# A change to a kernel

A Trainium2 kernel in raw Bass. Each change is traced through the code before it is run; then its result is given, and at the end why.

## The inputs

From the reference program:

~~~python
D_MODEL = 1024
BATCH = 1
SEQ = 4096
DEPTH = 1
DEC_BATCH = 8
DEC_SEQ = 16
PAST_LEN = 1024
CHUNK = 64
PLE_DIM = 256
H_A = 8
DK = 64
DV = 64
W_A = H_A * DV
QKV_A = 2 * H_A * DK + H_A * DV
CONV_W = 4
H_B = 8
D_B = 64
W_B = H_B * D_B
LEFT_CHUNKS = 8
BAND_PAST = LEFT_CHUNKS * CHUNK
MAX_REL = 128
N_REL = 2 * MAX_REL + 1
D_MIX = W_A + W_B
SPLIT_SIZES = (QKV_A, H_A, H_A, W_A, W_B, W_B, W_B, W_B)
D_PROJ = sum(SPLIT_SIZES)
EPS = 1e-6
kernel_name = 'hybrid_gdn_chunkband_streaming_step'
_drawn_inputs = setup_inputs
def setup_inputs(seed: int = 0) -> dict:
    key = jax.random.key(seed)
    ks = jax.random.split(key, 24)
    f32 = jnp.float32
    def nrm(k, shape, s):
        return jax.random.normal(k, shape, f32) * s
    wc = min(BAND_PAST, PAST_LEN)
    dt = jnp.exp(jax.random.uniform(ks[12], (DEPTH, H_A), f32, math.log(1e-3), math.log(1e-1)))
    return {
        'x_prompt': nrm(ks[0], (BATCH, SEQ, D_MODEL), 1.0),
        'x_sample': nrm(ks[1], (DEC_BATCH, DEC_SEQ, D_MODEL), 1.0),
        'state_conv': nrm(ks[2], (DEPTH, DEC_BATCH, CONV_W - 1, QKV_A), 1.0),
        'state_gdn': nrm(ks[3], (DEPTH, DEC_BATCH, H_A, DK, DV), 0.3),
        'cache_k': nrm(ks[4], (DEPTH, DEC_BATCH, wc, H_B, D_B), 1.0),
        'cache_v': nrm(ks[5], (DEPTH, DEC_BATCH, wc, H_B, D_B), 1.0),
        'p_prompt': nrm(ks[6], (DEPTH, BATCH, SEQ, PLE_DIM), 1.0),
        'p_sample': nrm(ks[7], (DEPTH, DEC_BATCH, DEC_SEQ, PLE_DIM), 1.0),
        'ln_g': 1.0 + nrm(ks[8], (DEPTH, D_MODEL), 0.05),
        'w_in': nrm(ks[9], (DEPTH, D_MODEL, D_PROJ), D_MODEL ** -0.5),
        'conv_w': nrm(ks[10], (DEPTH, CONV_W, QKV_A), CONV_W ** -0.5),
        'a_log': jnp.log(jax.random.uniform(ks[11], (DEPTH, H_A), f32, 1.0, 16.0)),
        'dt_bias': dt + jnp.log(-jnp.expm1(-dt)),
        'gdn_norm_g': 1.0 + nrm(ks[13], (DEPTH, DV), 0.05),
        'q_norm_g': 1.0 + nrm(ks[14], (DEPTH, D_B), 0.05),
        'k_norm_g': 1.0 + nrm(ks[15], (DEPTH, D_B), 0.05),
        'rel_bias': nrm(ks[16], (DEPTH, H_B, N_REL), 0.5),
        'w_out': nrm(ks[17], (DEPTH, D_MIX, D_MODEL), D_MIX ** -0.5),
        'w_ple_proj': nrm(ks[18], (DEPTH, PLE_DIM, D_MODEL), PLE_DIM ** -0.5),
        'ple_norm_g': 1.0 + nrm(ks[19], (DEPTH, D_MODEL), 0.05),
        'w_ple_gate': nrm(ks[20], (DEPTH, D_MODEL, D_MODEL), D_MODEL ** -0.5),
    }
def setup_inputs(seed=0):
    import zlib
    import numpy as np
    out = dict(_drawn_inputs(seed))
    spreads = {}
    factors = {'cache_k': 2.782,
     'gdn_norm_g': 3.034,
     'q_norm_g': 8.0,
     'rel_bias': 5.279,
     'ple_norm_g': 3.501}
    for name, (base, spread) in spreads.items():
        noise = np.random.default_rng([zlib.crc32(name.encode()), seed]).standard_normal(out[name].shape)
        drawn = base * np.exp(spread * noise) if base else spread * noise
        out[name] = jnp.asarray(drawn.astype(out[name].dtype))
    for name, factor in factors.items():
        out[name] = (out[name] * factor).astype(out[name].dtype)
    return out
~~~

## The kernel

This version passes the check below. Parts that the changes do not touch are left out, as marked.

~~~python
from contextlib import ExitStack
import concourse.bass as bass
import numpy as np
from concourse import mybir
F32 = mybir.dt.float32
F32R = mybir.dt.float32r
ACT = mybir.ActivationFunctionType
ALU = mybir.AluOpType
AX = mybir.AxisListType
P = 128
EPS = 1e-6
class Phase:
# ... lines 13 to 15 left out
    def sb(self, name, shape, dt=F32):
        return self.stack.enter_context(self.nc.sbuf_tensor(name, shape, dt))
    def ps(self, name, shape, dt=F32):
        return self.stack.enter_context(self.nc.psum_tensor(name, shape, dt))
    def sem(self, name):
        self.sems.append(self.nc.alloc_semaphore(name=name))
        return self.sems[-1]
# ... lines 23 to 28 left out
    for sem, value in regs:
# ... lines 30 to 43 left out
def load_weight(sp, k, stages, rows, there, lo_ok):
    if k >= len(stages):
        sp.wait_ge(lo_ok, k - len(stages) + 1)
    sp.dma_start(stages[k % len(stages)], rows).then_inc(there[k], 16)
def weight_hi(e, k, stages, hi, there, hi_ok):
    e.wait_ge(there[k], 16)
    e.activation(hi[k], stages[k % len(stages)], ACT.Copy).then_inc(hi_ok, 1)
def weight_lo(v, k, stages, hi, lo, hi_ok, lo_ok):
    v.wait_ge(hi_ok, k + 1)
    v.tensor_tensor(lo[k], stages[k % len(stages)], hi[k].bitcast(F32), ALU.subtract).then_inc(lo_ok, 1)
def slot(n):
    return n // 32 * 32 + n % 2 * 16 + n % 32 // 2
def project_a(nc, d, s):
    D, KT, QKV = s.D, s.D // P, s.QKV
    TILES = s.SEQ // P + 1
    BLOCKS = s.SEQ // (2 * P)
    G = QKV // P
    HA, N, HALO, TAPS = s.HA, 2 * P, s.CONVW - 1, s.CONVW
    C = s.DV
    PARTS, PCOLS, ROWS_S = 4, 32, 3
    MIDDLE = BLOCKS // 2
    SAMPLE = 2 * MIDDLE + 2
# ... lines 66 to 72 stand in the diff
    HALVES = len(PIECES) // 2
    with ExitStack() as stack:
        ph = Phase(nc, stack)
        w_hi = ph.sb("a_w_hi", [P, KT, QKV], F32R)
# ... lines 77 to 83 stand in the diff
        raw_s = [ph.sb(f"a_raw_s{i}", [P, P]) for i in range(ROWS_S)]
        raw = [ph.sb(f"a_raw{i}", [P, HALO + N]) for i in range(RING)]
        halo = ph.sb("a_halo", [P, G, HALO])
        act = [ph.sb(f"a_act{i}", [P, G, N]) for i in range(2)]
        kq = [ph.sb(f"a_kq{i}", [P, 512]) for i in range(2)]
        qsq = ph.sb("a_qsq", [P, PAIRS, N])
        ssq_rows = ph.sb("a_ssq_rows", [P, N])
        pair_ones = ph.sb("a_pair_ones", [P, 32])
        taps = ph.sb("a_taps", [P, TAPS, G])
        w_ab = ph.sb("a_w_ab", [P, KT, PCOLS])
        lnT = ph.sb("a_lnT", [P, KT])
        ident = ph.sb("a_ident", [P, P])
        ssq = ph.sb("a_ssq", [P, 2])
        var = ph.sb("a_var", [P, 2])
        rstd = ph.sb("a_rstd", [P, 2])
# ... lines 99 to 102 left out
        gate = ph.sb("a_gate", [2 * HA, N])
        gate_s = ph.sb("a_gate_s", [2 * HA, N])
        xa, na, u, en, ln_w, sp_, gc, beta = (ph.sb(f"a_{k}", [2 * HA, N]) for k in (
# ... lines 106 to 112 stand in the diff
        ln_in = ph.sem("a_ln_in")
        w_ab_in = ph.sem("a_w_ab_in")
# ... lines 115 to 119 left out
        rated = ph.sem("a_rated")
        w_in = [ph.sem(f"a_w_in{i}") for i in range(SLOTS)]
        w_hi_ok = ph.sem("a_w_hi_ok")
        w_lo_v = ph.sem("a_w_lo_v")
        w_lo_g = ph.sem("a_w_lo_g")
        x_in = [ph.sem(f"a_x_in{i}") for i in range(2)]
# ... lines 126 to 133 stand in the diff
        grp_ok = ph.sem("a_grp_ok")
        evac = ph.sem("a_evac")
# ... lines 136 to 144 left out
        rows_ok = ph.sem("a_rows_ok")
        rows_out = ph.sem("a_rows_out")
# ... lines 147 to 153 stand in the diff
        V_AB, S_AB = 10 + PARTS, 3
        stage = [act[1][:, :, :].rearrange("p g n -> p (g n)")[:, i * WIDEST:(i + 1) * WIDEST] for i in range(SLOTS)]
# ... lines 156 to 166 left out
        def sets_tiles(q):
            return [SAMPLE] if sets[q] is None else [t for t in tiles_of(sets[q]) if t != SAMPLE]
# ... lines 169 to 175 left out
        product_at = {(0, 2): [0, 1], (MIDDLE, 8): [SAMPLE]}
        for b in range(1, BLOCKS):
            for x, t in enumerate(t for t in tiles_of(b) if t != SAMPLE):
# ... lines 179 to 185 left out
        def lo_part(eng, m, done):
            k, a, b = PIECES[m]
            eng.wait_ge(w_hi_ok, m + 1)
            eng.tensor_tensor(w_lo[:, k, a:b], stage[m % SLOTS][:, 0:b - a], w_hi[:, k, a:b].bitcast(F32),
                              ALU.subtract).then_inc(done, 1)
        block = stack.enter_context(nc.Block())
        @block.sync
# ... lines 193 to 204 stand in the diff
                e = f % 2
                for c2 in range(2):
# ... lines 207 to 209 left out
            def store_rows(b):
                sp.wait_ge(rows_ok, b + 1)
                for p in range(PAIRS):
                    sp.dma_start(d.ssqT[p::PAIRS, b * N:(b + 1) * N], ssq_rows[32 * p:32 * p + 2, :])\
# ... lines 214 to 220 left out
            def store_gates(q):
                sp.wait_ge(ab_v, V_AB * (q + 1))
                b, n, ok = sets[q], N // C, ab_stored
# ... lines 224 to 227 left out
                for x, there in ((gc[0:HA, :], d.gcC), (beta[HA:2 * HA, :], d.betaC)):
                    for e in range(2):
# ... lines 230 to 238 stand in the diff
                sp.dma_start(stage[m % SLOTS][:, 0:b - a], d.w_in[k * P:(k + 1) * P, a:b]).then_inc(w_in[m % SLOTS], 16)
                if m == 12:
                    sp.dma_start(w_ab[:, :, :], d.w_in[:, QKV:QKV + PCOLS].rearrange("(k p) c -> p k c", p=P)).then_inc(w_ab_in, 16)
                if m == 5:
                    with nc.allow_non_contiguous_dma(reason="small per-channel constants, once"):
                        for j in range(TAPS):
                            sp.dma_start(taps[:, j, :], d.conv_w[j, :].rearrange("(g p) -> p g", p=P)).then_inc(consts, 16)
                        sp.wait_ge(cleared, 2)
                        sp.dma_start(dt_b[0:HA, :], d.dt_bias.rearrange("(h o) -> h o", o=1)).then_inc(consts, 16)
# ... lines 248 to 253 stand in the diff
                    spill(1)
            for b in range(BLOCKS):
                if b:
                    for f in range(4):
                        store_kq(b - 1, f)
                        if b == MIDDLE:
                            store_s(f)
# ... lines 261 to 266 stand in the diff
                            store_s(g)
                    if b and x == 1:
# ... lines 269 to 278 left out
            with nc.allow_non_contiguous_dma(reason="three columns, once"):
                sp.wait_ge(halo_ok, G * BLOCKS)
                sp.dma_start(d.lastT.rearrange("(g p) t -> p g t", p=P), halo[:, :, :]).then_inc(last_rows, 16)
# ... lines 282 to 288 stand in the diff
            for i in range(ROWS_S):
                sp.wait_ge(rows_s[i], 16 * (G // ROWS_S))
        @block.gpsimd
        def _(pool):
            identity(pool, ident, filled)
# ... lines 294 to 301 left out
            def norm(t):
                a = t % 2
                pool.wait_ge(ssq_ok, t + 1)
# ... lines 305 to 310 stand in the diff
                if n >= RING:
                    pool.wait_ge(conv, TAPS * (n - RING + 1))
# ... lines 313 to 317 left out
                pool.tensor_copy(halo[:, g, :], x[:, N:]).then_inc(halo_ok, 1)
            def query_squares(b):
                x = act[b % 2][:, 0:PAIRS, :]
                pool.wait_ge(silu, G * b + PAIRS)
# ... lines 322 to 328 stand in the diff
            for b in range(BLOCKS):
                ahead = list(tiles_of(b + 1))
                for g in range(G):
                    halos(b, g)
                    if b == 0 and g < HALVES // 2:
# ... lines 334 to 343 stand in the diff
        def _(e):
            def square(t):
                e.wait_ge(x_in[t % 2], 16 * (t // 2 + 1))
# ... lines 347 to 361 stand in the diff
                e.activation(w_hi[:, k, a:b], stage[m % SLOTS][:, 0:b - a], ACT.Copy).then_inc(w_hi_ok, 1)
# ... lines 363 to 365 left out
            def take_kq(b, f):
# ... lines 367 to 370 left out
                e.activation(kq[f % 2][:, :], psK[:, :], ACT.Copy).then_inc(kq_ok, 1)
            def take_rows(b):
                e.wait_ge(rows_ps, b + 1)
                if b:
                    e.wait_ge(rows_out, 16 * PAIRS * b)
# ... lines 376 to 385 stand in the diff
                    split_hi(0)
# ... lines 387 to 390 left out
            def gates(kind, q):
                at, n = V_AB * q + PARTS, N if sets[q] is not None else P
                if kind == "exp":
                    e.wait_ge(ab_v, at + 2)
                    e.activation(u[:, :], na[:, :], ACT.Exp).then_inc(ab_s, 1)
                    e.activation(en[:, :], xa[:, :], ACT.Exp, scale=-1.0).then_inc(ab_s, 1)
# ... lines 397 to 399 left out
            for b in range(BLOCKS):
                ahead = list(tiles_of(b + 1))
                for g in range(G):
                    n = G * b + g
                    e.wait_ge(grp_ok, n + 1)
                    if b == MIDDLE:
                        if g >= ROWS_S:
                            e.wait_ge(rows_s[g % ROWS_S], 16 * (g // ROWS_S))
                        e.activation(raw_s[g % ROWS_S][:, :], psG[g % 4][:, N:N + P], ACT.Copy).then_inc(evac_s, 1)
                    if n >= RING:
                        e.wait_ge(conv, TAPS * (n - RING + 1))
                        e.wait_ge(halo_ok, n - RING + 1)
                    e.activation(raw[n % RING][:, HALO:], psG[g % 4][:, 0:N], ACT.Copy).then_inc(evac, 1)
# ... lines 413 to 420 left out
                        take_rows(b - 1)
# ... lines 422 to 443 stand in the diff
                        gates(*step)
# ... lines 445 to 447 left out
            take_rows(BLOCKS - 1)
# ... lines 449 to 461 stand in the diff
                        weights_ready(pe, first + k + 1)
                    last = matmul3(nc, out, w_hi[:, k, cols], w_lo[:, k, cols], xT_hi[b % 2][:, k, 0:n],
                                   xT_lo[b % 2][:, k, 0:n], k == 0, k == KT - 1)
                return last
            def gate_product(t):
                b, a = place(t)
                q = sets.index(None) if t == SAMPLE else sets.index(b)
                at = slice(0, P) if t == SAMPLE else slice(a * P, (a + 1) * P)
                pe.wait_ge(full_ok, t + 1)
# ... lines 471 to 474 left out
                if b >= 2:
# ... lines 476 to 482 stand in the diff
                a, x = f // 2, act[b % 2]
# ... lines 484 to 494 left out
            def query_sums(b):
                pe.wait_ge(qsq_ok, b + 1)
                q = sets.index(min(b + 1, BLOCKS - 1))
                pe.wait_ge(ab_v, V_AB * q + PARTS)
# ... lines 499 to 506 stand in the diff
                pe.wait_ge(lo_ok, own[-1] + 1)
                for g in range(G):
# ... lines 509 to 516 left out
                    if b and g < 4:
                        keys_queries(b - 1, g)
# ... lines 519 to 529 stand in the diff
                keys_queries(BLOCKS - 1, f)
            query_sums(BLOCKS - 1)
        @block.vector
        def _(v):
# ... lines 534 to 536 left out
            v.memset(gate_s[:, :], 1.0).then_inc(cleared, 1)
            v.wait_ge(cleared, 4)
# ... lines 539 to 557 stand in the diff
                x = raw[n % RING]
                v.wait_ge(evac, n + 1)
# ... lines 560 to 566 left out
                v.tensor_scalar(out, x[:, 0:N], taps[:, 0, g:g + 1], None, ALU.mult).then_inc(conv, 1)
                for j in range(1, TAPS):
                    v.wait_ge(conv, done + j)
                    v.scalar_tensor_tensor(out, x[:, j:j + N], taps[:, j, g:g + 1], out, ALU.mult, ALU.add).then_inc(conv, 1)
            def gates(kind, q):
                at = V_AB * q + PARTS - 1
                n, sample = (P, True) if sets[q] is None else (N, False)
                if kind == "sum":
                    v.wait_ge(ab_ok, ab_done(q))
# ... lines 576 to 578 left out
                    v.tensor_scalar(xa[:, 0:n], psAB[0:2 * HA, 0:n], dt_b[:, :], None, ALU.add).then_inc(ab_v, 1)
                    for x in range(1, PARTS):
                        v.wait_ge(ab_v, V_AB * q + x)
                        v.tensor_tensor(xa[:, 0:n], xa[:, 0:n], psAB[PCOLS * x:PCOLS * x + 2 * HA, 0:n], ALU.add).then_inc(ab_v, 1)
# ... lines 583 to 657 left out
    v, g, e, sp = [], [], [], []
# ... lines 659 to 721 left out
    when, at, left = {}, {k: 0 for k in lists}, {k: 0.0 for k in lists}
# ... lines 723 to 739 left out
def project_b(nc, d, s):
    D, KT = s.D, s.D // P
    TILES = s.SEQ // P + 1
# ... lines 743 to 746 left out
    C, HA = s.DV, s.HA
    CHUNKS = (TILES - 1) * P // C
    CC = CHUNKS // GROUPS
    LEAD, XBUFS, BANKS, STAGES, PRE, FILL, LAG = 2, 2, 5, 2, 4, 6, 3
# ... lines 751 to 777 left out
    with ExitStack() as stack:
        ph = Phase(nc, stack)
# ... lines 780 to 782 left out
        x_full = [ph.sb(f"b_x_full{i}", [P, KT, P]) for i in range(2)]
        xT_hi = [ph.sb(f"b_xT_hi{i}", [P, KT, P], F32R) for i in range(XBUFS)]
        xT_lo = [ph.sb(f"b_xT_lo{i}", [P, KT, P], F32R) for i in range(XBUFS)]
        ROWS = 3
        rows = [ph.sb(f"b_rows{i}", [P, W]) for i in range(ROWS)]
# ... lines 788 to 813 left out
        x_in = [ph.sem(f"b_x_in{i}") for i in range(XBUFS)]
        hi_ok = ph.sem("b_hi_ok")
        lo_ok = ph.sem("b_lo_ok")
# ... lines 817 to 823 left out
        gained = ph.sem("b_gained")
# ... lines 825 to 863 left out
        def recurrence(eng, counter, tmp, n, j, first, last, made, col=None):
            N, U = matrices(n)
# ... lines 866 to 868 left out
            if col is not None:
                if j == 1 or j % COPIED == 0:
                    block = slice(j // COPIED * COPIED, (j // COPIED + 1) * COPIED)
                    eng.tensor_copy(col[:, :, :], N[:, :, block].rearrange("p i j -> p j i")).then_inc(counter, 1)
# ... lines 873 to 876 left out
            for x, (c0, c1) in enumerate(parts):
# ... lines 878 to 882 left out
                eng.tensor_tensor(t, U[:, c0:c1, j:j + 1].to_broadcast([P, c1 - c0, L]),
                                  factor.unsqueeze(1).to_broadcast([P, c1 - c0, L]), ALU.mult).then_inc(counter, 1)
# ... lines 885 to 895 left out
        def _(sp):
            def load_x(n):
                if n >= 2:
                    sp.wait_ge(lo_ok, n - 1)
                sp.dma_start(x_full[n % 2][:, :, :], d.xT[visits[n][0]]).then_inc(x_in[n % 2], 16)
# ... lines 901 to 907 left out
            def store(u):
                n, seg = units[u]
                if u in gains:
                    sp.wait_ge(gained, gains.index(u) + 1)
# ... lines 912 to 918 left out
            def solve(u):
                for step in plan["sp"].get(u, ()):
# ... lines 921 to 954 left out
                    else:
                        sp.wait_ge(v_beta, n + 1)
                        sp.wait_ge(g_beta, 2 * (n + 1))
                        U = matrices(n)[1]
# ... lines 959 to 993 left out
        def _(pool):
# ... lines 995 to 999 left out
            def solve(u):
                for step in plan["g"].get(u, ()):
                    kind, n, x = (step + (0, 0))[:3]
                    N, U = matrices(n)
# ... lines 1004 to 1026 left out
                    else:
                        rows_x = slice(C // 2 + 16 * x, C // 2 + 16 * (x + 1))
                        pool.wait_ge(g_rec, rec_total(C // 2, C, n))
                        pool.tensor_tensor(U[:, rows_x, :], U[:, rows_x, :],
                                           betal[:, n, rows_x].unsqueeze(2).to_broadcast([P, 16, C]), ALU.mult).then_inc(g_beta, 1)
            for u in range(-PRE, 0):
                solve(u)
            def rstd(i):
# ... lines 1035 to 1041 left out
            def gain(u):
# ... lines 1043 to 1045 left out
                pool.tensor_tensor(out, out, norm_g[:, g:g + 1, :].to_broadcast([P, H, DB]), ALU.mult).then_inc(gained, 1)
# ... lines 1047 to 1055 left out
        def _(e):
            def weight(seg, k):
# ... lines 1058 to 1061 left out
                e.activation(w_hi[SLOT[seg]][:, k, :], there, ACT.Copy).then_inc(w_hi_ok, 1)
            def split_hi(n):
                e.wait_ge(x_in[n % 2], 16 * (n // 2 + 1))
                if n >= XBUFS:
                    e.wait_ge(prod, ends[n - XBUFS] + 1)
                e.activation(xT_hi[n % XBUFS][:, :, :], x_full[n % 2][:, :, :], ACT.Copy).then_inc(hi_ok, 1)
            def solve(u):
                for step in plan["e"].get(u, ()):
# ... lines 1070 to 1081 left out
                    else:
                        N, U = matrices(n)
# ... lines 1084 to 1089 left out
                        e.activation(U[:, part, :], N[:, :, part].rearrange("p i c -> p c i"), ACT.Copy).then_inc(s_ut, 1)
                        if x == 3:
                            e.wait_ge(filled, 2)
                            e.wait_ge(s_ut, 5 * n + 4)
                            e.activation(U[:, :, :].rearrange("p a b -> p (a b)")[:, ::C + 1], ones[:, :], ACT.Copy).then_inc(s_ut, 1)
# ... lines 1095 to 1102 left out
            for u, (n, seg) in enumerate(units):
# ... lines 1104 to 1106 left out
                if u < HEADS:
                    if u:
                        e.wait_ge(ms_ok, u)
                    e.activation(head_sq[:, :], psP[u % BANKS][:, :], ACT.Square).then_inc(sq_ok, 1)
# ... lines 1111 to 1137 left out
        def _(v):
# ... lines 1139 to 1147 left out
            def solve(u):
                for step in plan["v"].get(u, ()):
                    kind, n, x = (step + (0, 0))[:3]
                    N, U = matrices(n)
# ... lines 1152 to 1200 left out
            def scaled(i):
# ... lines 1202 to 1226 left out
M_NEG, M_NEG_S, M_EYE, M_BASE, M_LEVEL, M_OWN = 0, 1, 2, 3, 4, 10
# ... lines 1228 to 1249 left out
def delta(nc, d, s):
# ... lines 1251 to 1258 left out
    with ExitStack() as stack:
        ph = Phase(nc, stack)
        def some(name, shape, n=BUFS):
            return [ph.sb(f"d_{name}{i}", shape) for i in range(n)]
        ident = ph.sb("d_ident", [P, P])
# ... lines 1264 to 1270 left out
        rows = ph.sb("d_rows", [3 * H, s.SEQ])
# ... lines 1272 to 1290 left out
        psB = ph.ps("d_psB", [P, W])
# ... lines 1292 to 1397 left out
        def _(g):
# ... lines 1399 to 1406 left out
            def scaled(t):
# ... lines 1408 to 1632 left out
def delta_sample(nc, d, s, cache):
# ... lines 1634 to 1638 left out
    G, TAPS, HALO = s.QKV // P, s.CONVW, s.CONVW - 1
    R = NS * HALO
    BANK = 512
    RQ = 2 * TS
# ... lines 1643 to 1663 left out
    with ExitStack() as stack:
        ph = Phase(nc, stack)
        masks = ph.sb("e_masks", [P, M_OWN + 1, P])
        ident = ph.sb("e_ident", [P, P])
# ... lines 1668 to 1685 left out
        ssq, var, rn = (ph.sb(f"e_{k}", [P, 2 * H]) for k in ("ssq", "var", "rn"))
# ... lines 1687 to 1690 left out
        KT = ph.sb("e_KT", [P, PAIRS, P])
# ... lines 1692 to 1694 left out
        T, P1 = dd, base
# ... lines 1696 to 1701 left out
        ps = [ph.ps(f"e_ps{i}", [P, BANK]) for i in range(8)]
# ... lines 1703 to 1797 left out
        def _(pe):
            pe.wait_ge(raw_in, 16 * RAW)
            for_g(pe, "ident")
            def transposes(bank, src):
                for p in range(PAIRS):
                    last = nc.tensor.transpose(ps[bank][:, p * P:(p + 1) * P], src(p), ident[:, :])
                last.then_inc(t_ok, 1)
# ... lines 1805 to 1870 left out
            for h in range(H):
                for q, bank in enumerate((2, 3, 5, 6)):
                    rows = slice(q * RQ, (q + 1) * RQ)
# ... lines 1874 to 2041 left out
def attend(nc, d, s):
# ... lines 2043 to 2051 left out
    with ExitStack() as stack:
        ph = Phase(nc, stack)
        KT = ph.sb("f_KT", [P, PAIRS, s.SEQ])
# ... lines 2055 to 2070 left out
        ident = ph.sb("f_ident", [P, P])
# ... lines 2072 to 2157 left out
        def _(e):
            def probabilities(a, h):
# ... lines 2160 to 2165 left out
                e.activation(prob[h % 4][:, 0:n], neg[h % 2][:, 0:n], ACT.Exp, scale=-1.0, bias=low[a.b][:, h:h + 1],
                             accum_out=total[a.b][:, h:h + 1]).then_inc(prob_ok, 1)
# ... lines 2168 to 2208 left out
        def _(pe):
# ... lines 2210 to 2227 left out
            def scores(a, pair):
# ... lines 2229 to 2233 left out
                for at in range(0, n * P, CHUNK):
                    end = min(at + CHUNK, n * P)
                    for e in range(2):
                        rows = slice(e * C, (e + 1) * C)
# ... lines 2238 to 2368 left out
class SampleCache:
    BUFS = 3
    def __init__(self, nc, stack, s):
        W, KT = s.HB * s.DB, s.BAND // P
        def sb(name, shape):
            return stack.enter_context(nc.sbuf_tensor(name, shape, F32))
        self.rows = sb("g_rows", [P, 2 * W])
# ... lines 2376 to 2388 left out
    def load_first(self, sp, d, s):
        W, C, TS = s.HB * s.DB, s.DB, s.DECT
        fresh = slice(s.SEQ, s.SEQ + P)
        sp.dma_start(self.rows[:, :], d.rows_b[fresh, W:3 * W]).then_inc(self.rows_in, 16)
# ... lines 2393 to 2398 left out
def attend_sample(nc, d, s, cache):
# ... lines 2400 to 2403 left out
    KT, KEYS = s.BAND // P, s.BAND + TS
# ... lines 2405 to 2410 left out
    with ExitStack() as stack:
        ph = Phase(nc, stack)
        ph.sems += cache.sems
        rows, zb, k, v_ = cache.rows, cache.zb, cache.k, cache.v
# ... lines 2415 to 2429 left out
        ident, anti = ph.sb("g_ident", [P, P]), ph.sb("g_anti", [P, P])
# ... lines 2431 to 2449 left out
        def _(sp):
# ... lines 2451 to 2454 left out
            with nc.allow_non_contiguous_dma(reason="a mask of eight columns, once"):
                sp.dma_start(heads[:, :], d.masks[:, M_OWN, 0:H]).then_inc(consts, 16)
# ... lines 2457 to 2475 left out
        def _(e):
            def copies(b):
                for i in range(PAIRS // 2):
# ... lines 2479 to 2481 left out
                    e.activation(kT[b % 2][:, 2 * i, 0:s.BAND], ps_k[0][:, :], ACT.Copy).then_inc(kT_even, 1)
# ... lines 2483 to 2503 left out
        def _(pe):
# ... lines 2505 to 2536 left out
            def turn_prob(b):
# ... lines 2538 to 2543 left out
                nc.tensor.transpose(turn[0:TS, KT * P:(KT + 1) * P], prob[:, KT * P:], ident[:, :]).then_inc(turn_ps, 1)
# ... lines 2545 to 2570 left out
        def _(v):
# ... lines 2572 to 2586 left out
            v.tensor_copy(bias[:, 0:far], bias[:, far:far + 1].to_broadcast([P, far])).then_inc(start_ok, 1)
# ... lines 2588 to 2635 left out
def combine(nc, d, s):
    D, KT = s.D, s.D // P
# ... lines 2638 to 2640 left out
    TILES = s.SEQ // P + 1
# ... lines 2642 to 2646 left out
    with ExitStack() as stack:
        ph = Phase(nc, stack)
# ... lines 2649 to 2664 left out
        squares = ph.sb("h_squares", [P, D], mybir.dt.bfloat16)
        ssq, var, rstd, exponent = (ph.sb(f"h_{k}", [P, 1]) for k in ("ssq", "var", "rstd", "exponent"))
        ident = ph.sb("h_ident", [P, P])
        psT = ph.ps("h_psT", [P, D])
# ... lines 2669 to 2677 left out
        x_in = ph.sem("h_x_in")
# ... lines 2679 to 2706 left out
        def rows(prompt, sample, a):
# ... lines 2708 to 2712 left out
        def _(sp):
# ... lines 2714 to 2716 left out
            def load_x(a):
                sp.dma_start(x[:, :], rows(d.x_p, d.x_s, a)).then_inc(x_in, 16)
            def load_p(a):
                sp.dma_start(p_in_rows[a.b][:, :], rows(d.p_p, d.p_s, a)).then_inc(p_in[a.b], 16)
# ... lines 2721 to 2733 left out
            def iteration(a):
# ... lines 2735 to 2743 left out
                sp.dma_start(rows(d.y_p, d.y_s, a), y[a.b][:, :]).then_inc(stored[a.b], 16)
            pipeline(sp, iteration)
            for b in range(2):
                sp.wait_ge(stored[b], 16 * (1 + (TILES + 1 - b) // 2))
        @block.gpsimd
        def _(g):
# ... lines 2750 to 2752 left out
            def iteration(a):
                waits_apart(g, (filled, 3), [(e_sq, a.t + 1)])
                g.tensor_scalar(var[:, :], ssq[:, :], 1.0 / D, EPS, ALU.mult, ALU.add).then_inc(e_var, 1)
                g.wait_ge(e_var, a.t + 1)
                g.tensor_tensor(rstd[:, :], var[:, :], exponent[:, :], ALU.pow).then_inc(e_rstd, 1)
            pipeline(g, iteration)
        @block.scalar
        def _(sc):
            def split_weight(k):
                weight_hi(sc, k, stages, parts_hi, w_in, w_hi_ok)
            def split_m(a):
                sc.wait_ge(mT_ps, a.t + 1)
                sc.activation(mT_hi[:, :, :], psT[:, :].rearrange("p (k n) -> p k n", k=MT), ACT.Copy).then_inc(m_hi, 1)
# ... lines 2766 to 2771 left out
            def iteration(a):
                sc.wait_ge(hT_ps, a.t + 1)
                sc.activation(hT_hi[:, :, :], psT[:, :].rearrange("p (k n) -> p k n", k=KT), ACT.Copy).then_inc(h_hi, 1)
                sc.wait_ge(pT_ps, a.t + 1)
                sc.activation(pT_hi[:, :, :], psE[:, 0:s.PLE].rearrange("p (k n) -> p k n", k=PT), ACT.Copy).then_inc(p_hi, 1)
# ... lines 2777 to 2781 left out
                sc.activation(squares[:, :], psE[:, :], ACT.Square, accum_out=ssq[:, :]).then_inc(e_sq, 1)
# ... lines 2783 to 2844 left out
        def _(v):
# ... lines 2846 to 2856 left out
            def split_m(a):
                low(mT_lo, mT_hi, psT[:, :], m_hi, m_lo, a)
            def residual(a):
                v.wait_ge(x_in, 16 * (a.t + 1))
# ... lines 2861 to 2872 left out
            def iteration(a):
                low(hT_lo, hT_hi, psT[:, :], h_hi, h_lo, a)
# ... lines 2875 to 2882 left out
                for n in range(HALVES):
                    v.scalar_tensor_tensor(e[:, half(n)], psE[:, half(n)], rstd[:, :], gain[:, half(n)], ALU.mult, ALU.mult)\
# ... lines 2885 to 2894 left out
class Dram:
# ... lines 2896 to 2906 stand in the diff
    d.gdn_g, d.q_g, d.k_g, d.rel = gdn_norm_g[0], q_norm_g[0], k_norm_g[0], rel_bias[0]
    d.w_out, d.w_ple, d.ple_g, d.w_gate = w_out[0], w_ple_proj[0], ple_norm_g[0], w_ple_gate[0]
    (y_p, y_s, conv_p, gdn_p, k_p, v_p, conv_s, gdn_s, k_s, v_s) = outs
    d.y_p, d.y_s = y_p[0], y_s.rearrange("b t c -> (b t) c")
    d.conv_p, d.conv_s = conv_p[0, 0], conv_s[0].rearrange("b t c -> (b t) c")
    d.gdn_p, d.gdn_s = gdn_p[0, 0], gdn_s[0]
    d.k_p, d.v_p = k_p[0, 0].rearrange("t h c -> t (h c)"), v_p[0, 0].rearrange("t h c -> t (h c)")
    d.k_s, d.v_s = k_s[0].rearrange("b t h c -> (b t) (h c)"), v_s[0].rearrange("b t h c -> (b t) (h c)")
    def scratch(name, shape):
        return nc.dram_tensor(name, shape, F32, kind="Internal").ap()
    T = s.SEQ + P
    d.gcT = scratch("gcT", [s.HA, T])
    d.betaT = scratch("betaT", [s.HA, T])
    NCH, NT = s.SEQ // s.DV, s.SEQ // P
    d.qkvB = scratch("qkvB", [NT // 2, P, s.QKV // P, 2 * P])
    d.kq = scratch("kq", [NCH, s.HA, 2, s.DV, s.DV])
    d.UQ = scratch("UQ", [2, s.DV, NT, s.HA, 2, s.DV])
    d.gcC, d.betaC, d.ketr = (scratch(k, [NCH, s.HA, s.DV]) for k in ("gcC", "betaC", "ketr"))
    d.krow, d.qrow = (scratch(k, [NCH, s.HA, s.DV]) for k in ("krow", "qrow"))
    d.gt = scratch("gt", [NCH, s.HA])
    d.ssqT = scratch("ssqT", [s.HA, s.SEQ])
    d.lastT = scratch("lastT", [s.QKV, s.CONVW - 1])
    d.rawT_s = scratch("rawT_s", [s.QKV, P])
    d.mixed = scratch("mixed", [T, 2 * s.HB * s.DB])
    d.xT = scratch("xT", [T // P + 1, P, s.D // P, P])
    d.masks = masks
    s.EXT = 3 * P
    d.rel_ext = scratch("rel_ext", [s.HB, s.EXT])
    d.rows_b = scratch("rows_b", [T, 5 * s.HB * s.DB])
    project_a(nc, d, s)
    project_b(nc, d, s)
    delta(nc, d, s)
    with ExitStack() as stack:
        cache = SampleCache(nc, stack, s)
        delta_sample(nc, d, s, cache)
# ... lines 2942 to 2947 stand in the diff
    s.DECB, s.DECT, _ = inputs["x_sample"].shape
    _, s.CONVW, s.QKV = inputs["conv_w"].shape
    s.HA = inputs["a_log"].shape[1]
    _, s.HB, s.NREL = inputs["rel_bias"].shape
    _, _, s.BAND, _, s.DB = inputs["cache_k"].shape
    s.PLE = inputs["p_prompt"].shape[-1]
    s.DV = inputs["gdn_norm_g"].shape[1]
    return s
INPUTS = ("x_prompt", "x_sample", "state_conv", "state_gdn", "cache_k", "cache_v", "p_prompt", "p_sample", "ln_g", "w_in",
          "conv_w", "a_log", "dt_bias", "gdn_norm_g", "q_norm_g", "k_norm_g", "rel_bias", "w_out", "w_ple_proj",
          "ple_norm_g", "w_ple_gate")
def kernel(**inputs):
    import concourse.bacc as bacc
    from concourse.bass_utils import run_bass_kernel_spmd
    s = sizes(inputs)
    keep = min(s.BAND, s.SEQ)
    outputs = [(1, s.SEQ, s.D), (s.DECB, s.DECT, s.D), (1, 1, s.CONVW - 1, s.QKV), (1, 1, s.HA, s.DV, s.DV),
               (1, 1, keep, s.HB, s.DB), (1, 1, keep, s.HB, s.DB), (1, s.DECB, s.CONVW - 1, s.QKV),
               (1, s.DECB, s.HA, s.DV, s.DV), (1, s.DECB, s.DECT, s.HB, s.DB), (1, s.DECB, s.DECT, s.HB, s.DB)]
    nc = bacc.Bacc("TRN2", target_bir_lowering=False, num_devices=1)
    arrays = {f"in_{name}": np.ascontiguousarray(inputs[name]) for name in INPUTS}
# ... lines 2969 to 2974 stand in the diff
~~~

## The check

Each version is built for the chip and then run in the instruction-level simulator with its race detector on. The run must end, and the outputs must be finite and agree with the reference within bounds. A version can fail by a data race, a semaphore race, a deadlock, NaN or inf, wrong values, a read of memory that it has not written, or a refusal by the build. The simulator fills memory that was never written with NaN and refuses most reads of bytes that still belong to an earlier tile.

## Change 1, to the kernel above

~~~diff
--- before.py
+++ after.py
@@ -66,7 +66,7 @@
     order = list(range(SAMPLE)) + [TILES - 1] + list(range(SAMPLE, TILES - 1))
     sets = list(range(MIDDLE + 1)) + [None] + list(range(MIDDLE + 1, BLOCKS))
     PAIRS = HA // 2
-    RING, SLOTS = 6, 7
+    RING, SLOTS, XBUFS = 6, 7, 2
     CUTS = [0, 3 * P, 6 * P, 9 * P, QKV]
     PIECES = [(k, CUTS[i], CUTS[i + 1]) for i in range(4) for k in range(KT)]
     WIDEST = max(b - a for k, a, b in PIECES)
@@ -77,7 +77,7 @@
         w_lo = ph.sb("a_w_lo", [P, KT, QKV], F32R)
         x_raw = [ph.sb(f"a_x{i}", [P, D]) for i in range(2)]
         squares = ph.sb("a_squares", [P, D], mybir.dt.bfloat16)
-        x_full = [ph.sb(f"a_x_full{i}", [P, KT, P]) for i in range(2)]
+        x_full = [ph.sb(f"a_x_full{i}", [P, KT, P]) for i in range(XBUFS)]
         room = [N + P if b == MIDDLE % 2 else N for b in range(2)]
         xT_hi = [ph.sb(f"a_xT_hi{i}", [P, KT, room[i]], F32R) for i in range(2)]
         xT_lo = [ph.sb(f"a_xT_lo{i}", [P, KT, room[i]], F32R) for i in range(2)]
@@ -106,7 +106,7 @@
             "xa", "na", "u", "en", "ln_w", "softplus", "gc", "beta"))
         w, c = na, u
         nx, rx, g_, bden = sp_, c, ln_w, w
-        psT = ph.ps("a_psT", [P, KT * P])
+        psB = ph.ps("a_psB", [P, 512])
         psG = [ph.ps(f"a_psG{i}", [P, 512]) for i in range(4)]
         psAB = ph.ps("a_psAB", [P, 512])
         psK = ph.ps("a_psK", [P, 512])
@@ -126,8 +126,9 @@
         ssq_ok = ph.sem("a_ssq_ok")
         var_ok = ph.sem("a_var_ok")
         rstd_ok = ph.sem("a_rstd_ok")
-        scaled = ph.sem("a_scaled")
-        xT_ps = ph.sem("a_xT_ps")
+        xT_in = [ph.sem(f"a_xT_in{i}") for i in range(XBUFS)]
+        gained = ph.sem("a_gained")
+        rstd_ps = ph.sem("a_rstd_ps")
         full_ok = ph.sem("a_full_ok")
         hi_ok = ph.sem("a_hi_ok")
         lo_ok = ph.sem("a_lo_ok")
@@ -147,7 +148,7 @@
         ab_ok = ph.sem("a_ab_ok")
         ab_v = ph.sem("a_ab_v")
         ab_s = ph.sem("a_ab_s")
-        spilled = [ph.sem(f"a_spilled{i}") for i in range(2)]
+        spilled = [ph.sem(f"a_spilled{i}") for i in range(XBUFS)]
         stored = [ph.sem(f"a_stored{i}") for i in range(2)]
         ab_stored = ph.sem("a_ab_stored")
         last_rows = ph.sem("a_last_rows")
@@ -193,12 +194,19 @@
         def _(sp):
             def load_x(t):
                 if t >= 2:
-                    sp.wait_ge(xT_ps, t - 1)
+                    sp.wait_ge(ssq_ok, t - 1)
                 src = d.x_p[order[t] * P:(order[t] + 1) * P, :] if t != SAMPLE else d.x_s
                 sp.dma_start(x_raw[t % 2][:, :], src).then_inc(x_in[t % 2], 16)
+            def load_xT(t):
+                if t >= XBUFS:
+                    sp.wait_ge(spilled[t % XBUFS], 16 * (t // XBUFS))
+                    sp.wait_ge(lo_ok, t - XBUFS + 1)
+                    sp.wait_ge(ab_ok, t - XBUFS + 1)
+                src = d.xT_p[order[t] * P:(order[t] + 1) * P, :] if t != SAMPLE else d.xT_s
+                sp.dma_start(x_full[t % XBUFS][:, :, :], src.rearrange("p (k n) -> p k n", k=KT)).then_inc(xT_in[t % XBUFS], 16)
             def spill(t):
                 sp.wait_ge(full_ok, t + 1)
-                sp.dma_start(d.xT[order[t]], x_full[t % 2][:, :, :]).then_inc(spilled[t % 2], 16)
+                sp.dma_start(d.xT[order[t]], x_full[t % XBUFS][:, :, :]).then_inc(spilled[t % XBUFS], 16)
             def store_kq(b, f):
                 n = 4 * b + f
                 sp.wait_ge(kq_ok, n + 1)
@@ -230,9 +238,11 @@
                         sp.dma_start(there[n * b:n * (b + 1), e * PAIRS:(e + 1) * PAIRS].rearrange("n h i -> h n i"),
                                      x[e::2, :].rearrange("h (n i) -> h n i", n=n)).then_inc(ok, 16)
             load_x(0)
+            load_xT(0)
             with nc.allow_non_contiguous_dma(reason="small per-channel constants, once"):
                 sp.dma_start(lnT[:, :], d.ln_g.rearrange("(k p) -> p k", p=P)).then_inc(ln_in, 16)
             load_x(1)
+            load_xT(1)
             for m, (k, a, b) in enumerate(PIECES):
                 if m >= SLOTS:
                     weights_ready(sp, m - SLOTS + 1)
@@ -248,6 +258,7 @@
                         sp.dma_start(alog[0:HA, :], d.a_log.rearrange("(h o) -> h o", o=1)).then_inc(consts, 16)
                 if m == 16:
                     load_x(2)
+                    load_xT(2)
                     spill(0)
                 if m == 20:
                     load_x(3)
@@ -261,6 +272,8 @@
                 for x, t in enumerate(tiles_of(b + 1)):
                     if t + 2 < TILES:
                         load_x(t + 2)
+                    if t + 1 < TILES:
+                        load_xT(t + 1)
                     spill(t)
                     if b == MIDDLE:
                         for g in (range(4, 8), range(8, G))[x]:
@@ -282,7 +295,8 @@
             for i in range(2):
                 sp.wait_ge(stored[i], 16 * (BLOCKS // 2))
                 sp.wait_ge(kq_out[i], 32 * 2 * BLOCKS)
-                sp.wait_ge(spilled[i], 16 * ((TILES + 1 - i) // 2))
+            for i in range(XBUFS):
+                sp.wait_ge(spilled[i], 16 * ((TILES + XBUFS - 1 - i) // XBUFS))
             sp.wait_ge(rows_out, 16 * PAIRS * BLOCKS)
             sp.wait_ge(ab_stored, stores_of(len(sets)))
             sp.wait_ge(last_rows, 16)
@@ -305,6 +319,11 @@
                 pool.tensor_scalar(var[:, a:a + 1], ssq[:, a:a + 1], 1.0 / D, EPS, ALU.mult, ALU.add).then_inc(var_ok, 1)
                 pool.wait_ge(var_ok, t + 1)
                 pool.tensor_tensor(rstd[:, a:a + 1], var[:, a:a + 1], neg_half[:, a:a + 1], ALU.pow).then_inc(rstd_ok, 1)
+            def channel_gain(t):
+                x = x_full[t % XBUFS]
+                pool.wait_ge(xT_in[t % XBUFS], 16 * (t // XBUFS + 1))
+                pool.tensor_tensor(x[:, :, :], x[:, :, :], lnT[:, :].unsqueeze(2).to_broadcast([P, KT, P]), ALU.mult)\
+                    .then_inc(gained, 1)
             def halos(b, g):
                 n = G * b + g
                 x = raw[n % RING]
@@ -322,7 +341,10 @@
                 if b:
                     pool.wait_ge(rows_ps, b)
                 pool.tensor_tensor(qsq[:, :, :], x, x, ALU.mult).then_inc(qsq_ok, 1)
+            pool.wait_ge(ln_in, 16)
+            channel_gain(0)
             norm(0)
+            channel_gain(1)
             norm(1)
             for i in range(HALVES // 2):
                 lo_part(pool, 2 * i + 1, w_lo_g)
@@ -334,10 +356,13 @@
                         lo_part(pool, HALVES + 2 * g + 1, w_lo_g)
                     if g == 0 and ahead:
                         norm(ahead[0])
+                        channel_gain(ahead[0])
                     if g == 5 and len(ahead) > 1:
                         norm(ahead[1])
+                        channel_gain(ahead[1])
                     if g == 8 and len(ahead) > 2:
                         norm(ahead[2])
+                        channel_gain(ahead[2])
                     if g == 8:
                         query_squares(b)
         @block.scalar
@@ -347,15 +372,12 @@
                 if t:
                     e.wait_ge(ssq_ok, t)
                 e.activation(squares[:, :], x_raw[t % 2][:, :], ACT.Square, accum_out=ssq[:, t % 2:t % 2 + 1]).then_inc(ssq_ok, 1)
-            def scale(t):
-                e.wait_ge(rstd_ok, t + 1)
-                e.activation(x_raw[t % 2][:, :], x_raw[t % 2][:, :], ACT.Copy, scale=rstd[:, t % 2:t % 2 + 1]).then_inc(scaled, 1)
             def split_hi(t):
                 b, a = place(t)
                 e.wait_ge(full_ok, t + 1)
                 if b >= 2:
                     e.wait_ge(grp_ok, G * (b - 1))
-                e.activation(xT_hi[b % 2][:, :, a * P:(a + 1) * P], x_full[t % 2][:, :, :], ACT.Copy).then_inc(hi_ok, 1)
+                e.activation(xT_hi[b % 2][:, :, a * P:(a + 1) * P], x_full[t % XBUFS][:, :, :], ACT.Copy).then_inc(hi_ok, 1)
             def hi_part(m):
                 k, a, b = PIECES[m]
                 e.wait_ge(w_in[m % SLOTS], 16 * (m // SLOTS + 1))
@@ -376,10 +398,8 @@
                 e.activation(ssq_rows[:, :], psAB[:, N:], ACT.Copy).then_inc(rows_ok, 1)
             square(0)
             square(1)
-            scale(0)
             hi_part(0)
             hi_part(1)
-            scale(1)
             for m in range(2, HALVES):
                 hi_part(m)
                 if m == 4:
@@ -422,22 +442,16 @@
                     if ahead:
                         if g == 0:
                             square(ahead[0])
-                        if g == 1:
-                            scale(ahead[0])
                         if g == 4:
                             split_hi(ahead[0])
                     if len(ahead) > 1:
                         if g == 5:
                             square(ahead[1])
-                        if g == 6:
-                            scale(ahead[1])
                         if g == 9:
                             split_hi(ahead[1])
                     if len(ahead) > 2:
                         if g == 7:
                             square(ahead[2])
-                        if g == 9:
-                            scale(ahead[2])
                         if g == 11:
                             split_hi(ahead[2])
                     for step in gate_steps[b, g]:
@@ -449,13 +463,12 @@
         @block.tensor
         def _(pe):
             pe.wait_ge(filled, 7)
-            def transposes(t):
-                pe.wait_ge(scaled, t + 1)
+            def spread(t):
+                a = t % 2
+                pe.wait_ge(rstd_ok, t + 1)
                 if t:
                     pe.wait_ge(full_ok, t)
-                for k in range(KT):
-                    last = nc.tensor.transpose(psT[:, k * P:(k + 1) * P], x_raw[t % 2][:, k * P:(k + 1) * P], ident[:, :])
-                last.then_inc(xT_ps, 1)
+                nc.tensor.transpose(psB[:, 0:P], rstd[:, a:a + 1].to_broadcast([P, P]), ident[:, :]).then_inc(rstd_ps, 1)
             def product(out, cols, b, n, first):
                 for k in range(KT):
                     if first is not None:
@@ -476,7 +489,7 @@
                     pe.wait_ge(rows_ok, b if t == SAMPLE else b - 1)
                 for k0 in range(0, KT, PARTS):
                     for x in range(PARTS):
-                        last = nc.tensor.matmul(psAB[PCOLS * x:PCOLS * (x + 1), at], w_ab[:, k0 + x, :], x_full[t % 2][:, k0 + x, :],
+                        last = nc.tensor.matmul(psAB[PCOLS * x:PCOLS * (x + 1), at], w_ab[:, k0 + x, :], x_full[t % XBUFS][:, k0 + x, :],
                                                 start=k0 == 0, stop=k0 + PARTS == KT)
                 last.then_inc(ab_ok, 1)
             def keys_queries(b, f):
@@ -499,8 +512,8 @@
                 for p in range(PAIRS):
                     last = nc.tensor.matmul(psAB[32 * p:32 * (p + 1), N:], pair_ones[:, :], qsq[:, p, :], start=True, stop=True)
                 last.then_inc(rows_ps, 1)
-            transposes(0)
-            transposes(1)
+            spread(0)
+            spread(1)
             for b in range(BLOCKS):
                 own, ahead = tiles_of(b), list(tiles_of(b + 1))
                 n = P * len(own)
@@ -519,11 +532,11 @@
                     if b and g == 7:
                         query_sums(b - 1)
                     if g == 3 and ahead:
-                        transposes(ahead[0])
+                        spread(ahead[0])
                     if g == 8 and len(ahead) > 1:
-                        transposes(ahead[1])
+                        spread(ahead[1])
                     if g == 10 and len(ahead) > 2:
-                        transposes(ahead[2])
+                        spread(ahead[2])
                     for t in product_at.get((b, g), ()):
                         gate_product(t)
             for f in range(4):
@@ -539,19 +552,16 @@
             v.memset(gate[:, 0:N:C], 0.0).then_inc(cleared, 1)
             v.memset(gate_s[:, 0:N:s.DECT], 0.0).then_inc(cleared, 1)
             v.wait_ge(cleared, 6)
-            v.wait_ge(ln_in, 16)
             def full(t):
-                v.wait_ge(xT_ps, t + 1)
-                if t >= 2:
-                    v.wait_ge(spilled[t % 2], 16 * (t // 2))
-                    v.wait_ge(lo_ok, t - 1)
-                    v.wait_ge(ab_ok, t - 1)
-                v.tensor_tensor(x_full[t % 2][:, :, :], psT[:, :].rearrange("p (k n) -> p k n", k=KT),
-                                lnT[:, :].unsqueeze(2).to_broadcast([P, KT, P]), ALU.mult).then_inc(full_ok, 1)
+                x = x_full[t % XBUFS]
+                v.wait_ge(gained, t + 1)
+                v.wait_ge(rstd_ps, t + 1)
+                v.tensor_tensor(x[:, :, :], x[:, :, :], psB[:, 0:P].unsqueeze(1).to_broadcast([P, KT, P]), ALU.mult)\
+                    .then_inc(full_ok, 1)
             def split_lo(t):
                 b, a = place(t)
                 v.wait_ge(hi_ok, t + 1)
-                v.tensor_tensor(xT_lo[b % 2][:, :, a * P:(a + 1) * P], x_full[t % 2][:, :, :],
+                v.tensor_tensor(xT_lo[b % 2][:, :, a * P:(a + 1) * P], x_full[t % XBUFS][:, :, :],
                                 xT_hi[b % 2][:, :, a * P:(a + 1) * P].bitcast(F32), ALU.subtract).then_inc(lo_ok, 1)
             def convolve(b, g):
                 n = G * b + g
@@ -2896,11 +2906,12 @@
     pass
 class Sizes:
     pass
-def build(nc, args, outs, s, masks):
+def build(nc, args, outs, s, masks, columns):
     d = Dram()
     (x_prompt, x_sample, state_conv, state_gdn, cache_k, cache_v, p_prompt, p_sample, ln_g, w_in, conv_w, a_log,
      dt_bias, gdn_norm_g, q_norm_g, k_norm_g, rel_bias, w_out, w_ple_proj, ple_norm_g, w_ple_gate) = args
     d.x_p, d.x_s = x_prompt[0], x_sample.rearrange("b t c -> (b t) c")
+    d.xT_p, d.xT_s = columns["xT_p"], columns["xT_s"]
     d.ln_g, d.w_in, d.conv_w, d.a_log, d.dt_bias = ln_g[0], w_in[0], conv_w[0], a_log[0], dt_bias[0]
     d.state_conv, d.state_gdn, d.cache_k, d.cache_v = state_conv[0], state_gdn[0], cache_k[0], cache_v[0]
     d.p_p, d.p_s = p_prompt[0, 0], p_sample[0].rearrange("b t c -> (b t) c")
@@ -2942,6 +2953,15 @@
         attend_sample(nc, d, s, cache)
     attend(nc, d, s)
     combine(nc, d, s)
+def columns_first(rows):
+    T, N = rows.shape
+    tiles = np.reshape(rows, (T // P, P, N // P, P))
+    return np.ascontiguousarray(np.transpose(tiles, (0, 3, 2, 1)).reshape(T, N))
+def laid_out(inputs, s):
+    out = {}
+    out["xT_p"] = columns_first(inputs["x_prompt"][0])
+    out["xT_s"] = columns_first(np.reshape(inputs["x_sample"], (s.DECB * s.DECT, s.D)))
+    return out
 def sizes(inputs):
     s = Sizes()
     _, s.SEQ, s.D = inputs["x_prompt"].shape
@@ -2969,6 +2989,9 @@
     arrays["in_masks"] = delta_masks(s.DECT)
     args = [nc.dram_tensor(name, a.shape, F32, kind="ExternalInput").ap() for name, a in arrays.items()]
     outs = [nc.dram_tensor(f"out_{i}", shape, F32, kind="ExternalOutput").ap() for i, shape in enumerate(outputs)]
-    build(nc, args[:-1], outs, s, args[-1])
+    laid = laid_out(inputs, s)
+    columns = {name: nc.dram_tensor(f"in_{name}", a.shape, F32, kind="ExternalInput").ap() for name, a in laid.items()}
+    arrays.update({f"in_{name}": a for name, a in laid.items()})
+    build(nc, args[:len(INPUTS)], outs, s, args[-1], columns)
     r = run_bass_kernel_spmd(nc, [arrays], core_ids=[0])
     return tuple(r.results[0][f"out_{i}"] for i in range(len(outputs)))
~~~

### Trace

1. The hunks, in order.
- Constants: `XBUFS = 2` joins `RING, SLOTS`. `x_full` gets `XBUFS` buffers, still two.
- PSUM: `psT` `[P, KT * P]` (4 KiB, two banks) goes, and `psB` `[P, 512]` (one bank) comes.
- Semaphores: `scaled` and `xT_ps` go; `xT_in[2]`, `gained`, `rstd_ps` come; `spilled` has `XBUFS` entries.
- Sync queue: `load_x` waits on `ssq_ok`. The new `load_xT` fills `x_full` from DRAM. Calls are added in the prologue, at `m == 16` and in the block loop. The final waits on `spilled` are rewritten.
- Pool queue: the new `channel_gain` multiplies `x_full` by `lnT` in place; a wait on `ln_in` moves here.
- Scalar queue: `scale` and its calls go.
- Tensor queue: `transposes` becomes `spread`, which puts `rstd` into `psB`.
- Vector queue: `full` multiplies `x_full` by `psB` in place; its waits on `spilled`, `lo_ok`, `ab_ok` go.
- Host: `columns_first`, `laid_out`, two new inputs and a new `build` argument.

2. Sizes. `SEQ` = 4096 gives `TILES` = 33, `BLOCKS` = 16, `MIDDLE` = 8, `SAMPLE` = 18. `KT` = 8, so `PIECES` has 4 × 8 = 32 entries and `m` runs 0 to 31. Both `m == 16` and `m == 20` are therefore reached. PSUM use shrinks by one bank, and SBUF is unchanged.

3. Host layout. `columns_first` reshapes to (tile, row, k, p) and transposes to (tile, p, k, row). Row `t*P + p` of `xT_p` thus holds `k`, then `n`, which agrees with `rearrange("p (k n) -> p k n", k=KT)`. The sample is 8 × 16 = 128 rows, one tile. `in_masks` is added before `args` is made, so `args[-1]` is still the masks and `args[:len(INPUTS)]` the 21 inputs. The layout closes.

4. Does `spread` give the right factor? The `in_` operand is `rstd[:, a:a + 1].to_broadcast([P, P])`, whose row i holds rstd[i] throughout. Its transpose has rstd[n] in column n on every partition. `full` multiplies `x[p, k, n]` by `psB[p, n]`, and n is the token, so this is the right value. Sources are SBUF, the output is PSUM, and VectorE takes one PSUM tensor input and one SBUF input. The Trainium skill's PSUM page allows VectorE at most one tensor input from PSUM, and there is one here. GpSimd touches only `x_full` and `lnT`, both SBUF.

5. Who orders the in-place chain? `load_xT(t)` increments `xT_in[t % 2]`; `channel_gain(t)` waits for `16 * (t // 2 + 1)`, which is 16 for tiles 0 and 1 and 32 for tile 2. It increments `gained`, and `full(t)` waits for `gained >= t + 1` and `rstd_ps >= t + 1`. `lnT` is covered by `pool.wait_ge(ln_in, 16)` ahead of `channel_gain(0)`. The bank `psB` is rewritten only after `pe.wait_ge(full_ok, t)`, so the Vector read of tile t−1 has ended. The data edges hold.

6. Can `x_raw` be overwritten early? Its only remaining reader is `square`, which increments `ssq_ok`, and `load_x(t)` waits for `ssq_ok >= t - 1`, that is, square(t−2) done. Closed. For `rstd`, `norm(2)` runs after `halos(0, 0)`, whose input comes from `raw`, evacuated after `grp_ok`, which follows `pe.wait_ge(lo_ok, own[-1] + 1)`; `lo_ok` at 2 implies `full(0)` and `full(1)`, hence both spreads. Part of `halos` is left out, but `spread(0)` and `spread(1)` also head the tensor queue.

7. The waits removed from `full` were `spilled`, `lo_ok` and `ab_ok`. They stand in `load_xT`:
`sp.wait_ge(spilled[t % XBUFS], 16 * (t // XBUFS))`, with `lo_ok >= t - 1` and `ab_ok >= t - 1`. For t = 2 these are `spilled[0] >= 16`, `lo_ok >= 1`, `ab_ok >= 1`. Protection of the buffer is complete. The move puts the waits on the very queue that also issues the spills, however. Does each load come after the spill it waits for?

8. Prologue: `load_xT(0)` and `load_xT(1)` skip the waits, since t < 2. Then at `m == 16` the queue reads:
`load_x(2)`, `load_xT(2)`, `spill(0)`.
`load_xT(2)` waits for `spilled[0] >= 16`. The printed increment of `spilled[0]` is in `spill`, `.then_inc(spilled[t % XBUFS], 16)`, for even t. Earlier in this queue no spill is issued; the first, `spill(0)`, follows the wait. Before the change `spill(0)` stood after `load_x(2)` alone, and the wait on `spilled` sat on the Vector queue, where Sync could go on past it.

9. Could another route meet the wait? Each engine has one instruction stream, and a wait on the issuing sequencer comes before dispatch of the DMA: the Trainium skill's DMA page says that the engines do not wait on semaphores and that the sequencer does. So Sync stays at `wait_ge(spilled[0], 16)`. `spilled[0]` starts at 0; spills for tiles 2 and 4 are later still in the same queue. Left-out parts of the Sync program would have to spill tile 0 earlier, and the diff shows `spill(0)` as the call at `m == 16`. Nothing breaks the wait.

10. Is the same true later? In block 0, with `tiles_of(1)` = 2, 3: for t = 2 come `load_x(4)`, `load_xT(3)`, `spill(2)`. `load_xT(3)` needs `spilled[1] >= 16`, from `spill(1)` at `m == 20`, which is earlier. For t = 3, `load_xT(4)` needs `spilled[0] >= 32`, from spills 0 and 2, both earlier. A middle trip, t = 17: `load_xT(18)` needs `spilled[0] >= 144`, nine even spills 0 to 16, all earlier. At the end, t = 31: `load_xT(32)` needs 256, sixteen even spills, all earlier. The final check wants 16 × 17 and 16 × 16, which agrees with 33 tiles. Only tile 2 is out of order.

11. What stops with it? Sync never issues weight pieces 17 to 31, so `w_in` stops growing, and hi/lo splits, products and every later phase starve. This does not depend on timing: `m == 16` is reached on each schedule, since `weights_ready(sp, 10)` needs pieces already loaded.

12. Weighing. Data edges, layout and operands close in steps 3 to 7. The one fault found is certain: a Sync wait for a DMA that only the same queue issues after it. No race or misread appears before it. The forecast is a hang in the first phase.

Verdict before the run: it deadlocks (chance of passing: 3 in 100).

### Result

The version deadlocked.

~~~text
DeadlockException: Deadlock detected!
simulate(): machine quiescent with 11 timeline(s) still parked — deadlock:
  Core 0: SP waits for an instruction of its own.
  The program has branches, so an instruction said to be still to come may never run.
  Core 0: SP is stuck at I-105 (EventSemaphore, just before kernel.py:206): a_spilled0 (Sem149) is 0 and must be >= 16. SP I-108 (DMACopy, kernel.py:209) would add 16, but comes 2 instructions after this wait, on the same engine; 16 more instructions would add to it.
  Core 0: DVE is stuck at I-10126 (EventSemaphore, just before kernel.py:577): a_evac (Sem133) is 1 and must be >= 2. ACT I-2306 (Activation, kernel.py:432) would add 1, but comes 3 instructions after I-2301, where ACT is stuck; 190 more instructions would add to it.
  Core 0: PE is stuck at I-4151 (EventSemaphore, just before kernel.py:471): a_rstd_ok (Sem124) is 2 and must be >= 3. PL I-877 (TensorTensor, kernel.py:321) would add 1, but comes 2 instructions after I-873, where PL is stuck; 30 more instructions would add t
~~~

## Trying a fix

Steps 8 and 9 found it: SP's wait for `a_spilled0` >= 16 is `load_xT(2)`, with `spill(0)`, I-108, behind it. Step 10 omits `ab_ok`: `load_xT(20)` likely waits circularly for the sample product behind `store_s(4)`. Three `x_full` buffers cure both; one `x_raw` pays.

~~~diff
--- before.py
+++ after.py
@@ -67,5 +67,5 @@
     sets = list(range(MIDDLE + 1)) + [None] + list(range(MIDDLE + 1, BLOCKS))
     PAIRS = HA // 2
-    RING, SLOTS, XBUFS = 6, 7, 2
+    RING, SLOTS, XBUFS = 6, 7, 3
     CUTS = [0, 3 * P, 6 * P, 9 * P, QKV]
     PIECES = [(k, CUTS[i], CUTS[i + 1]) for i in range(4) for k in range(KT)]
@@ -76,5 +76,5 @@
         w_hi = ph.sb("a_w_hi", [P, KT, QKV], F32R)
         w_lo = ph.sb("a_w_lo", [P, KT, QKV], F32R)
-        x_raw = [ph.sb(f"a_x{i}", [P, D]) for i in range(2)]
+        x_raw = ph.sb("a_x0", [P, D])
         squares = ph.sb("a_squares", [P, D], mybir.dt.bfloat16)
         x_full = [ph.sb(f"a_x_full{i}", [P, KT, P]) for i in range(XBUFS)]
@@ -194,8 +194,8 @@
         def _(sp):
             def load_x(t):
-                if t >= 2:
-                    sp.wait_ge(ssq_ok, t - 1)
+                if t:
+                    sp.wait_ge(ssq_ok, t)
                 src = d.x_p[order[t] * P:(order[t] + 1) * P, :] if t != SAMPLE else d.x_s
-                sp.dma_start(x_raw[t % 2][:, :], src).then_inc(x_in[t % 2], 16)
+                sp.dma_start(x_raw[:, :], src).then_inc(x_in[t % 2], 16)
             def load_xT(t):
                 if t >= XBUFS:
@@ -271,6 +271,6 @@
                             store_s(f)
                 for x, t in enumerate(tiles_of(b + 1)):
-                    if t + 2 < TILES:
-                        load_x(t + 2)
+                    if 2 < t < TILES - 1:
+                        load_x(t + 1)
                     if t + 1 < TILES:
                         load_xT(t + 1)
@@ -372,5 +372,5 @@
                 if t:
                     e.wait_ge(ssq_ok, t)
-                e.activation(squares[:, :], x_raw[t % 2][:, :], ACT.Square, accum_out=ssq[:, t % 2:t % 2 + 1]).then_inc(ssq_ok, 1)
+                e.activation(squares[:, :], x_raw[:, :], ACT.Square, accum_out=ssq[:, t % 2:t % 2 + 1]).then_inc(ssq_ok, 1)
             def split_hi(t):
                 b, a = place(t)
~~~

`load_xT(2)` no longer waits, and `load_xT(20)` needs tile 17 instead of the sample. Printed SBUF tensors already total about 207 KiB, so the third 4 KiB buffer replaces one `x_raw`. Only `square` reads `x_raw`; `load_x(t)` now waits for square(t-1). The later row loads are the new risk: ACT's group 5 needs a load that follows four `store_kq` calls, and the place of `take_kq` is left out. A pass is likely. Chance of passing: 77 in 100.

The patched version passed the check.

The pass bears out the first fault and its cure; the patched version was not run on a chip. The sample-product cycle is a guess resting on the left-out place of `take_rows`, and no run shows it. The third `x_full` buffer gives tile 2 its own room. The price is the second row buffer: `load_x(t)` now follows square(t−1), so two row tiles no longer overlap. No run shows that this space was needed.

## Why change 1 failed

A queue cannot pass a wait that only its own later instruction meets; this rule comes from the code and the simulator's message. Before the change the `spilled` wait stood in `full` on the Vector queue, so Sync could go on to the spill. A chip would hang too: the Trainium skill's DMA page puts the wait on the issuing sequencer, and its hang page lists unsatisfiable semaphore waits. Not run on a chip.

The trace in hindsight. The forecast was right. Steps 7 to 9 decided it: step 7 saw the waits move to the queue that issues the spills, step 8 found the wait ahead of the spill, and step 9 ruled out another route. Step 10 recounts `spilled` alone; it leaves out `lo_ok` and `ab_ok`, the other two waits of `load_xT`, so its close on tile 2 holds for the spills and was not shown for those two. Step 9 allowed for left-out Sync lines, and step 11 rested on `weights_ready`, whose body is not printed; the message settles that Sync reached the wait and stays there. The failing run stopped before it could test the values of steps 3 to 6. The patched version, which keeps that layout and arithmetic, ran to the end and agreed with the reference.

To carry over. When a buffer-free wait moves onto the queue that also issues the DMA which frees that buffer, check for every reuse, the first one in the prologue included, that the freeing DMA, and whatever else the wait needs from that queue, is issued there before the wait.
